# A change to a kernel

A Trainium2 kernel in raw Bass. Each change is traced through the code before it is run; then its result is given, and at the end why.

## The inputs

From the reference program:

~~~python
D_MODEL = 1024
BATCH = 1
SEQ = 512
DEPTH = 1
CHUNK = 64
Q_BLOCK = 64
ROPE_THETA = 500000.0
EPS = 1e-6
A_HEADS = 8
A_HEAD_DIM = 64
A_WIDTH = A_HEADS * A_HEAD_DIM
IDX_HEADS = 16
IDX_DIM = 64
TOPK_MAX = 256
B_HEADS = 4
B_HEAD_DIM = 128
B_WIDTH = B_HEADS * B_HEAD_DIM
CONV_WIDTH = 4
IN_SIZES = (
    A_WIDTH, A_WIDTH, A_WIDTH, A_WIDTH,
    IDX_HEADS * IDX_DIM, IDX_DIM, IDX_HEADS,
    B_WIDTH, B_WIDTH, B_WIDTH, B_WIDTH, B_WIDTH,
    B_HEADS, B_HEADS,
    D_MODEL, D_MODEL,
)
N_IN = sum(IN_SIZES)
kernel_name = 'hybrid_dsa_mlstm_gated_merge'
_drawn_inputs = setup_inputs
def setup_inputs(seed: int = 0) -> dict:
    key = jax.random.key(seed)
    ks = jax.random.split(key, 12)
    f32 = jnp.float32
    x = jax.random.normal(ks[0], (BATCH, SEQ, D_MODEL), f32)
    norm_g = 1.0 + 0.05 * jax.random.normal(ks[1], (DEPTH, D_MODEL), f32)
    w_in = jax.random.normal(ks[2], (DEPTH, D_MODEL, N_IN), f32) * D_MODEL ** -0.5
    conv_w = jax.random.normal(ks[3], (DEPTH, CONV_WIDTH, 2 * B_WIDTH), f32) * CONV_WIDTH ** -0.5
    conv_b = 0.02 * jax.random.normal(ks[4], (DEPTH, 2 * B_WIDTH), f32)
    b_igate = 0.1 * jax.random.normal(ks[5], (DEPTH, B_HEADS), f32)
    b_fgate = 3.0 + 3.0 * jax.random.uniform(ks[6], (DEPTH, B_HEADS), f32)
    head_norm_g = 1.0 + 0.05 * jax.random.normal(ks[7], (DEPTH, B_WIDTH), f32)
    w_branch_a = jax.random.normal(ks[8], (DEPTH, A_WIDTH, D_MODEL), f32) * A_WIDTH ** -0.5
    w_branch_b = jax.random.normal(ks[9], (DEPTH, B_WIDTH, D_MODEL), f32) * B_WIDTH ** -0.5
    w_out = jax.random.normal(ks[10], (DEPTH, D_MODEL, D_MODEL), f32) * D_MODEL ** -0.5
    final_norm_g = 1.0 + 0.05 * jax.random.normal(ks[11], (D_MODEL,), f32)
    return {'x': x, 'norm_g': norm_g, 'w_in': w_in, 'conv_w': conv_w, 'conv_b': conv_b,
            'b_igate': b_igate, 'b_fgate': b_fgate, 'head_norm_g': head_norm_g,
            'w_branch_a': w_branch_a, 'w_branch_b': w_branch_b, 'w_out': w_out,
            'final_norm_g': final_norm_g}
def setup_inputs(seed=0):
    import zlib
    import numpy as np
    out = dict(_drawn_inputs(seed))
    spreads = {}
    factors = {'conv_b': 8.0, 'b_igate': 8.0, 'head_norm_g': 3.752}
    for name, (base, spread) in spreads.items():
        noise = np.random.default_rng([zlib.crc32(name.encode()), seed]).standard_normal(out[name].shape)
        drawn = base * np.exp(spread * noise) if base else spread * noise
        out[name] = __import__('jax').numpy.asarray(drawn.astype(out[name].dtype))
    for name, factor in factors.items():
        out[name] = (out[name] * factor).astype(out[name].dtype)
    return out
~~~

## The kernel

This version passes the check below. Parts that the changes do not touch are left out, as marked.

~~~python
from contextlib import ExitStack
import concourse.bass as bass
from concourse import mybir
ALU = mybir.AluOpType
ACT = mybir.ActivationFunctionType
F32 = mybir.dt.float32
F32R = mybir.dt.float32r
I32 = mybir.dt.int32
P = 128
D_MODEL = 1024
SEQ = 512
CHUNK = 64
EPS = 1e-6
A_HEADS, A_DIM = 8, 64
IDX_HEADS, IDX_DIM = 16, 64
QUAD = 4
B_HEADS, B_DIM = 4, 128
CONV_WIDTH = 4
TOPK = min(256, SEQ // 4)
ROPE_THETA = 500000.0
ROT = A_DIM // 4
HALF = ROT // 2
WIDTH = 512
TILES = SEQ // P
KT = D_MODEL // P
KW = WIDTH // P
SIZES = (("aq", 512), ("ak", 512), ("av", 512), ("az", 512), ("iq", 1024), ("ik", 64), ("iw", 16),
         ("bq", 512), ("bk", 512), ("bv", 512), ("bz", 512), ("bo", 512), ("bi", 4), ("bf", 4),
         ("ga", 1024), ("gb", 1024))
COL = {}
N_IN = 0
# ... lines 32 to 34 left out
SMALL_A = IDX_DIM + IDX_HEADS
SMALL = SMALL_A + 2 * B_HEADS
GROUPS = ("iq0", "iq1", "aq", "ak", "bq", "bk", "bv", "av", "bo", "bz", "az")
GROUP_COL = {"iq0": COL["iq"], "iq1": COL["iq"] + WIDTH, **{n: COL[n] for n in GROUPS[2:]}}
CHAN_GROUPS = ("bq", "bk")
UNITS = [("small", 0)] + [(g, j) for g in GROUPS for j in ((3, 2, 1) if g in ("iq0", "iq1") else range(TILES))]
UNIT = {u: n for n, u in enumerate(UNITS)}
N_IQ = 6
STAGED = [u for u in UNITS if u[0] in ("iq0", "iq1", "aq", "ak")]
SLOT = 1024
N_SMALL_SLOTS = 1
GATE0 = N_SMALL_SLOTS + 4 * len(GROUPS)
OUT0 = GATE0 + 3 * KT
N_SLOTS = OUT0 + KT
POOL_ROUNDS = (1, 2)
WARM = 13
DVE_SLOTS = (0, 3, OUT0 + 2, OUT0 + 4, OUT0 + 6, OUT0 + 7)
RAW = 3
LAST_PLACE = OUT0 + KT - 2
LATE0 = OUT0 + KT - 3
SPLIT = 7
RELUS = 2
def group_slot(g):
    return N_SMALL_SLOTS + 4 * GROUPS.index(g)
SCORES = [(i, h) for i in (3, 2, 1) for h in range(IDX_HEADS)]
ATTN = [(i, h) for i in range(TILES) for h in range(A_HEADS)]
def first_quarter(g):
    return 4 * [u[0] for u in UNITS].index(g)
def score_place(s):
    return first_quarter("iq1") + 4 + (4 * s) // 5
def attn_place(s):
    return first_quarter("bo") + 7 + s
SPLIT_AT = {attn_place(A_HEADS * i - 6) if i else first_quarter("bo"): i for i in range(TILES)}
def plan():
    at = {}
    def put(p, *job):
        at.setdefault(p, []).append(job)
    first = {g: first_quarter(g) for g in GROUPS}
    put(first["iq0"], "small_tok")
    put(first["iq0"] + 3, "ik_chan")
    put(first["iq0"] + 8, "gate_rows", 1)
    put(first["iq0"] + 8, "gate_rows", 0)
    put(first["iq1"] + 3, "gate_cols")
    for n, u in enumerate(STAGED):
        put(4 * UNIT[u] + 4 + 2, "stage_chan", n)
    for s in range(len(SCORES)):
        put(score_place(s), "score", s)
    for h in range(B_HEADS):
        p = first["av"] + 4 * h
        put(p, "qk_b", h, 0)
        put(p + 1, "qk_b", h, 1)
        put(p + 2, "qk_b", h, 2)
        put(p + 3, "qk_b", h, 3)
        for i in range(TILES):
            put(p + 4 + i, "pv_b", h, i)
    for p in range(len(ATTN) + 4):
        q = attn_place(p)
        if p >= 6 and p % QUAD == 2:
            put(q, "pv_a", p // QUAD - 1)
        if 2 <= p < len(ATTN) + 2:
            put(q, "probs_chan", p - 2)
        if p < len(ATTN):
            put(q, "qk_a", p)
    for j in range(TILES):
        put(first["bz"] + 4 * j + 7, "out_b_chan", j)
        if j < TILES - 1:
            put(first["az"] + 4 * j + 6, "out_a_chan", j)
    return at, first
SIDE, FIRST = plan()
OUT_UNITS = [(i, s, slice(s * WIDTH, (s + 1) * WIDTH)) for i in range(TILES) for s in range(2)][:-1] + \
    [(TILES - 1, 1, slice(WIDTH, WIDTH + WIDTH // 2)), (TILES - 1, 2, slice(WIDTH + WIDTH // 2, 2 * WIDTH))]
SHARE = 640
OA_LO_AT = {first_quarter("az") + 4 * j + 8: j for j in range(TILES - 2)}
LAST_SIDE = ("out_a_chan", TILES - 1)
RING_OF = {"small_tok": "tr", "ik_chan": "tr", "gate_rows": "tr", "gate_cols": "tr", "stage_chan": "tr",
           "probs_chan": "tr", "out_a_chan": "tr", "out_b_chan": "tr",
           "score": "q", "qk_b": "q", "qk_a": "q", "pv_b": "o", "pv_a": "o"}
def fills():
    n = {"tr": 0, "q": 0, "o": 0}
    last = {}
    bank, before, order = {}, {}, {}
    for job in [job for p in sorted(SIDE) for job in SIDE[p]] + [LAST_SIDE]:
        order[job] = len(order)
        ring = RING_OF[job[0]]
        if job[0] == "pv_a" and ATTN[QUAD * job[1]][1]:
            bank[job] = bank[("pv_a", job[1] - 1)]
            before[job] = None
        else:
            bank[job] = n[ring] % 2
            before[job] = last.get((ring, bank[job]))
            n[ring] += 1
        last[(ring, bank[job])] = job
    return bank, before, order
BANK, BEFORE, ORDER = fills()
OUT_ORDER = sorted([("out_a_chan", j) for j in range(TILES)] + [("out_b_chan", j) for j in range(TILES)],
                   key=ORDER.get)
ROUNDS = TOPK // 8
def round_plan():
    at = {}
    start = score_place(IDX_HEADS - 1) + 1
    place = start
    for r in range(ROUNDS):
        at.setdefault(place, []).append((3, r))
        place += 4 if first_quarter("ak") <= place < first_quarter("bq") else 2
    pairs = place
    assert pairs > score_place(len(SCORES) - 1)
    for r in range(ROUNDS):
        at.setdefault(pairs + 3 * r, []).append((2, r))
        at.setdefault(pairs + 3 * r, []).append((1, r))
    return at
TOPK_AT = round_plan()
NO_KEY = -3.0e38
TAKEN = -3.3e38
BETWEEN = -3.15e38
MASKED = -1.0e30
ROOT_SEED = 0x5F3759DF
def hybrid_kernel(nc, x, norm_g, w_in, conv_w, conv_b, b_igate, b_fgate, head_norm_g,
                  w_branch_a, w_branch_b, w_out, final_norm_g, ident_d, rope_d, out):
    ctx = ExitStack()
    with ctx:
        def sem(name):
            return ctx.enter_context(nc.semaphore(name))
        top = [(nc.sbuf_base + 31) // 32 * 32]
        def zone(size):
            at = top[0]
            top[0] += size
            return at
        def at(name, shape, dt, offset):
            return nc.alloc_sbuf_tensor_at(name, shape, dt, offset=offset)
        z_hhi, z_hlo = zone(16384), zone(16384)
        z_raw = zone(RAW * 4096)
        z_whi, z_wlo = zone(SPLIT * 4096), zone(SPLIT * 4096)
        z_const = zone(3328)
        z_negm = zone(2048)
        z_norm_b = zone(2048)
        z_a = zone(18432)
        z_b = zone(6144)
        z_c = zone(16384)
        z_e = zone(8192)
        z_d = zone(8192)
        z_h = zone(12288)
        z_f = zone(16384)
        z_g1 = zone(8256)
        z_g2 = zone(8256)
        h_hi = at("h_hi", [P, KT, SEQ], F32R, z_hhi)
        h_lo = at("h_lo", [P, KT, SEQ], F32R, z_hlo)
        w_raw = at("w_raw", [P, RAW, SLOT], F32, z_raw)
        w_hi = at("w_hi", [P, SPLIT, SLOT], F32R, z_whi)
        w_lo = at("w_lo", [P, SPLIT, SLOT], F32R, z_wlo)
        o = [z_const]
        def const(name, shape, dt=F32):
            size = 4
            for n in shape[1:]:
                size *= n
            t = at(name, shape, dt, o[0])
            o[0] += (size + 31) // 32 * 32
            assert o[0] <= z_const + 3328
            return t
# ... lines 193 to 208 left out
        top8 = const("top8", [P, TILES, 8])
        neg_max = const("neg_max", [P, len(ATTN)])
        p_sum = const("p_sum", [P, len(ATTN)])
        p_rec = const("p_rec", [P, len(ATTN)])
        den = const("den", [P, TILES, B_HEADS])
        root_t = const("root_t", [P, TILES, B_HEADS])
# ... lines 215 to 222 left out
        neg_m_d = nc.dram_tensor("neg_m_d", (B_HEADS, SEQ), F32).ap()
        neg_m_all = at("neg_m_all", [P, B_HEADS, SEQ], F32, z_h + 4096)
        ik_hi = at("ik_hi", [P, SEQ], F32R, z_a + 10240)
        ik_lo = at("ik_lo", [P, SEQ], F32R, z_a + 12288)
        PACKED = P * TILES * (TILES + 1) // 2
        sp = at("sp", [P, 2, PACKED], F32, z_a)
        decay = at("decay", [P, 2, SEQ], F32, z_a + 10240)
        norm_b_row = at("norm_b_row", [P, WIDTH], F32, z_norm_b)
        oa_hi = at("oa_hi", [P, KW, SEQ], F32R, z_f)
        oa_lo = at("oa_lo", [P, KW, SEQ], F32R, z_f + 8192)
        gate_ring = [at("gate_ring0", [P, WIDTH], F32, z_a + 16384), at("gate_ring1", [P, WIDTH], F32, z_negm)]
        score = at("score", [P, 3, WIDTH], F32, z_b)
# ... lines 235 to 241 left out
        nm_row = at("nm_row", [B_HEADS, SEQ], F32, z_c + 10240)
        small_t = at("small_t", [P, TILES, ROT], F32, z_c + 12288)
        k_parts = at("k_parts", [P, 2, A_HEADS // 2, SEQ], F32R, z_c)
        m_hi = at("m_hi", [P, KT, SEQ], F32R, z_c)
        m_lo = at("m_lo", [P, KT, SEQ], F32R, z_d)
        q_a = at("q_a", [P, TILES, KW, P], F32, z_e)
        q_twice = at("q_twice", [P, 2, 2, A_HEADS // 2, P], F32R, z_f)
        q_lo = at("q_lo", [P, 2, 2, A_HEADS // 2, P], F32R, z_f + 8192)
        v_a = at("v_a", [P, TILES, WIDTH], F32, z_d)
        stage = at("stage", [P, 2, WIDTH], F32, z_h)
        conv_acc = at("conv_acc", [P, 2, SEQ], F32, z_h)
        probs = at("probs", [P, 2, SEQ], F32, z_h)
        probs_t = at("probs_t", [P, QUAD, SEQ], F32, z_h + 4096)
        gated = at("gated", [P, 2, WIDTH], F32, z_e)
        assert z_b == z_a + 18432
        w_late = [at(f"w_late{n}", [P, SLOT], F32, place)
                  for n, place in enumerate((z_a + 16384, z_a + 20480, z_h + 8192))]
        x_norm = at("x_norm", [P, TILES, D_MODEL], F32, z_f)
        iq_parts = at("iq_parts", [P, 2, IDX_HEADS // 2, 3 * P], F32R, z_f)
        assert z_g1 == z_f + 16384
        qk_b = at("qk_b", [P, 2 * B_HEADS, SEQ], F32, z_f)
        ob_hi = at("ob_hi", [P, KW, SEQ], F32R, z_a)
        ob_lo = at("ob_lo", [P, KW, SEQ], F32R, z_a + 8192)
        v_b = at("v_b", [P, TILES, B_HEADS, B_DIM + 1], F32, z_g1)
        o_at = at("o_at", [P, TILES, KW, P], F32, z_g1)
        cell = at("cell", [P, TILES, B_HEADS, B_DIM + 1], F32, z_g2)
        sig = at("sig", [P, 2, 2, WIDTH], F32, z_g1)
        prod = at("prod", [P, 2, 2, WIDTH], F32, z_g2)
        x_again = at("x_again", [P, TILES, D_MODEL], F32, z_hhi)
        final_row = at("final_row", [P, D_MODEL], F32, z_a + 8192)
        w_last = [at("w_last_hi", [P, SLOT], F32R, z_f), at("w_last_lo", [P, SLOT], F32R, z_f + 4096)]
        y_tok = at("y_tok", [P, 2, D_MODEL], F32, z_hlo)
        y_norm = at("y_norm", [P, 2, D_MODEL], F32, z_hlo + 8192)
        square = at("square", [P, 2, WIDTH], F32, z_g1)
        pj = [ctx.enter_context(nc.psum_tensor(f"pj{b}", [P, WIDTH], F32)) for b in range(2)]
        tr = [ctx.enter_context(nc.psum_tensor(f"tr{b}", [P, WIDTH], F32)) for b in range(2)]
        qb = [ctx.enter_context(nc.psum_tensor(f"qb{b}", [P, WIDTH], F32)) for b in range(2)]
        ob = [ctx.enter_context(nc.psum_tensor(f"ob{b}", [P, WIDTH], F32)) for b in range(2)]
        start_banks = [pj[0], pj[1], tr[0], tr[1], qb[0], qb[1], ob[0], ob[1]]
        BANKS = {"tr": tr, "q": qb, "o": ob}
        x_in = [sem(f"x_in{j}") for j in range(TILES)]
        const_in = sem("const_in")
        late_in = sem("late_in")
# ... lines 285 to 337 left out
        probs_made = sem("probs_made")
        probs_t_made = sem("probs_t_made")
        o_at_made = sem("o_at_made")
        oa_gated = sem("oa_gated")
        b_var_made = sem("b_var_made")
# ... lines 343 to 362 left out
        y_scaled = sem("y_scaled")
        y_scaled_act = sem("y_scaled_act")
        stored = [sem(f"stored{b}") for b in range(2)]
        dve_step = sem("dve_step")
        act_step = sem("act_step")
        pool_step = sem("pool_step")
        block = ctx.enter_context(nc.Block())
        def slot_pos(n):
            if n < GATE0:
                return n % SPLIT
            if n < OUT0:
                return (GATE0 + 3 * ((n - GATE0) // 3 % 2) + (n - GATE0) % 3) % SPLIT
            if n == LAST_PLACE:
                return SPLIT
            return (n - OUT0 + GATE0 + 6 - (n > LAST_PLACE)) % SPLIT
        def split_slot(n):
            p = slot_pos(n)
            return (w_last[0][:, :], w_last[1][:, :]) if p == SPLIT else (w_hi[:, p, :], w_lo[:, p, :])
        def raw_place(n):
            return n % RAW if n < LATE0 else RAW + n - LATE0
        def raw_slot(n):
            return w_raw[:, n % RAW, :] if n < LATE0 else w_late[n - LATE0][:, :]
        def slot_before(n):
            for m in range(n - 1, -1, -1):
                if slot_pos(m) == slot_pos(n):
                    return m
            return None
        def out_bank(m):
            return (len(UNITS) + 2 * KT + m) % 2
        def wait_lo(eng, n):
            if n in DVE_SLOTS:
                eng.wait_ge(lo_by_dve, DVE_SLOTS.index(n) + 1)
            else:
                eng.wait_ge(lo_by_pool, sum(1 for m in range(n + 1) if m not in DVE_SLOTS))
        def remainder(eng, n):
            if n in POOL_ROUNDS:
                eng.wait_ge(hi_by_pool, POOL_ROUNDS.index(n) + 1)
            else:
                eng.wait_ge(hi_made, sum(1 for m in range(n + 1) if m not in POOL_ROUNDS))
            m = slot_size(n)
            hi, lo = split_slot(n)
            eng.tensor_tensor(lo[:, 0:m], raw_slot(n)[:, 0:m], hi[:, 0:m].bitcast(F32), ALU.subtract).then_inc(lo_by_dve if n in DVE_SLOTS else lo_by_pool, 1)
        def slot_size(n):
            return KT * SMALL if n == 0 else SLOT
        def bank_of(job):
            return BANKS[RING_OF[job[0]]][BANK[job]]
        def wait_full(eng, job):
            eng.wait_ge(side_done, ORDER[job] + 1)
        def wait_read(eng, job):
            kind = job[0]
            if kind == "small_tok":
                eng.wait_ge(small_copied, 1)
            elif kind == "ik_chan":
                eng.wait_ge(ik_lo_made, 1)
            elif kind == "gate_rows":
                eng.wait_ge(rows_read, 2 - job[1])
            elif kind == "gate_cols":
                eng.wait_ge(gate_tok_made, 1)
            elif kind == "stage_chan":
                if STAGED[job[1]][0] == "aq":
                    eng.wait_ge(q_a_turned, job[1] - N_IQ + 1)
                else:
                    eng.wait_ge(part_lo_made, 2 * part_unit(job) + 2)
            elif kind == "score":
                eng.wait_ge(relu_made, job[1] + 1)
            elif kind == "qk_b":
                eng.wait_ge(sp_made, job[1] * TILES + job[2] + 1)
            elif kind == "pv_b":
                eng.wait_ge(cell_made, job[1] * TILES + job[2] + 1)
            elif kind == "qk_a":
                eng.wait_ge(z_made, job[1] + 1)
            elif kind == "probs_chan":
                eng.wait_ge(probs_t_made, job[1] + 1)
            elif kind == "pv_a":
                eng.wait_ge(o_at_made, ATTN[QUAD * job[1]][0] + 1)
            elif kind == "out_a_chan":
                eng.wait_ge(oa_gated, job[1] + 1)
            else:
                eng.wait_ge(o_lo, OUT_ORDER.index(job) + 1)
        def wait_unit_read(eng, u):
            if u >= len(UNITS) + 2 * KT:
                eng.wait_ge(y_added, u - len(UNITS) - 2 * KT + 1)
            elif u >= len(UNITS):
                eng.wait_ge(sig_made, u - len(UNITS) + 1)
            elif UNITS[u] in STAGED:
                eng.wait_ge(rotated, STAGED.index(UNITS[u]) + 1)
            elif UNITS[u][0] in CHAN_GROUPS:
                eng.wait_ge(conv_done, u - UNIT[("bq", 0)] + 1)
            elif UNITS[u][0] == "bo":
                eng.wait_ge(bo_scaled, UNITS[u][1] + 1)
            elif UNITS[u][0] in ("bz", "az"):
                eng.wait_ge(zt_made, u - UNIT[("bz", 0)] + 1)
            else:
                eng.wait_ge(unit_out, u + 1)
        def wait_slot_used(eng, n):
            if n < N_SMALL_SLOTS:
                eng.wait_ge(unit_full, 1)
            elif n < GATE0:
                g, q = divmod(n - N_SMALL_SLOTS, 4)
                if q < 3:
                    eng.wait_ge(slot_used, 3 * g + q + 1)
                else:
                    eng.wait_ge(unit_full, max(u for u, v in enumerate(UNITS) if v[0] == GROUPS[g]) + 1)
            elif n < OUT0:
                c, q = divmod(n - GATE0, 3)
                if q < 2:
                    eng.wait_ge(unit_full, len(UNITS) + 2 * c + q + 1)
                else:
                    eng.wait_ge(branch_full, 2 * c + 2)
        def part(job, e):
            g, j = STAGED[job[1]]
            same, other = slice(e * A_DIM, (e + 1) * A_DIM), slice((1 - e) * A_DIM, (2 - e) * A_DIM)
            src = bank_of(job)[same, :].rearrange("p (b t) -> p b t", t=P)
            if g == "ak":
                cols = slice(j * P, (j + 1) * P)
                return src, k_parts[same, e, :, cols], k_parts[other, e, :, cols]
            b0 = 0 if g == "iq0" else 4
            cols = slice((j - 1) * P, j * P)
            return src, iq_parts[same, e, b0:b0 + 4, cols], iq_parts[other, e, b0:b0 + 4, cols]
        def part_unit(job):
            return job[1] if job[1] < N_IQ else job[1] - TILES
        def unit_slots(u):
            g, j = UNITS[u]
            if g == "small":
                return []
            n = group_slot(g) + 4
            if g in ("iq0", "iq1"):
                return {3: [n, n + 1], 2: [n + 2], 1: [n + 3]}[j]
            if g == "az":
                return [n + j] if j < 3 else []
            return [n + j]
        def slots_quarter(u):
            if u == UNIT[("iq0", 3)]:
                return 0
            return 1 if u + 1 < len(UNITS) and UNITS[u + 1][0] != UNITS[u][0] else -1
        @block.sync
        def _(sp):
            w_in_k = w_in.rearrange("(k p) n -> p k n", p=P)
            wa_k = w_branch_a.rearrange("(k p) n -> p k n", p=P)
            wb_k = w_branch_b.rearrange("(k p) n -> p k n", p=P)
            x_t = x.rearrange("(t p) d -> p t d", p=P)
            for j in range(TILES):
                sp.dma_start(x_tok[:, j, :], x_t[:, j, :]).then_inc(x_in[j], 16)
            def load(n):
                r = raw_place(n)
                if RAW <= n < LATE0:
                    wait_lo(sp, n - RAW)
                raw = raw_slot(n)
                if n == 0:
# ... lines 512 to 514 left out
                    sp.dma_start(small[:, :, SMALL_A:SMALL], w_in_k[:, :, COL["bi"]:COL["bi"] + 2 * B_HEADS])\
                        .then_inc(raw_in[r], 16)
                elif n < GATE0:
                    g, q = divmod(n - N_SMALL_SLOTS, 4)
                    c = GROUP_COL[GROUPS[g]]
                    sp.dma_start(raw.rearrange("p (k n) -> p k n", n=WIDTH),
                                 w_in_k[:, 2 * q:2 * q + 2, c:c + WIDTH]).then_inc(raw_in[r], 16)
                elif n < OUT0:
                    c, q = divmod(n - GATE0, 3)
                    dst = raw.rearrange("p (k n) -> p k n", n=P)
                    if q < 2:
# ... lines 526 to 530 left out
                else:
                    k = n - OUT0
                    sp.dma_start(raw, w_out[k * P:(k + 1) * P, :]).then_inc(raw_in[r], 16)
            for n in range(LATE0):
                if n == OUT0:
                    wait_full(sp, LAST_SIDE)
                    for late in range(LATE0, N_SLOTS):
# ... lines 538 to 552 left out
                if n == group_slot("bo"):
                    sp.wait_ge(relu_used, len(SCORES))
                    sp.dma_start(norm_b_row[:, :], head_norm_g.partition_broadcast(P)).then_inc(norm_row_in, 16)
            wait_slot_used(sp, OUT0 - 2)
            sp.dma_start(x_again[:, :, :], x_t).then_inc(x_again_in, 16)
            sp.wait_ge(branch_full, 2 * KT)
# ... lines 559 to 565 left out
        def raw_count(n):
            def dmas(m):
                return 2 if m == 0 or (GATE0 <= m < OUT0 and (m - GATE0) % 3 == 2) else 1
            return 16 * sum(dmas(m) for m in range(n + 1) if raw_place(m) == raw_place(n))
        @block.gpsimd
        def _(pool):
            steps = [2]
            def step(ins):
                steps[0] += 1
                ins.then_inc(pool_step, 1)
                pool.wait_ge(pool_step, steps[0])
# ... lines 577 to 582 left out
            def side(p):
# ... lines 584 to 590 left out
                if p in SPLIT_AT:
                    i = SPLIT_AT[p]
                    for e in range(2):
# ... lines 594 to 596 left out
                        pool.tensor_tensor(q_lo[same, i % 2, e, :, :], q_a[same, i, :, :],
                                           hi.bitcast(F32), ALU.subtract).then_inc(q_lo_made, 1)
                        pool.wait_ge(q_lo_made, 2 * i + e + 1)
                for job in SIDE.get(p, []):
# ... lines 601 to 628 left out
            def gated_cell(j):
                ring = gated[:, j % 2, :].rearrange("p (h d) -> p h d", d=B_DIM)
                pool.wait_ge(zg_scaled, j + 1)
                pool.wait_ge(b_normed, j + 1)
                pool.tensor_tensor(ring, ring, cell[:, j, :, 0:B_DIM], ALU.mult).then_inc(gated_b_made, 1)
            for u, (g, j) in enumerate(UNITS):
# ... lines 635 to 646 left out
                if (g, j) == ("bq", 0):
                    wait_full(pool, ("score", len(SCORES) - 1))
                    pool.memset(v_b[:, :, :, B_DIM:B_DIM + 1], 1.0).then_inc(v_ones_made, 1)
                if g == "bz":
# ... lines 651 to 667 left out
        def _(act):
            steps = [0]
            def link(ins):
                steps[0] += 1
                ins.then_inc(act_step, 1)
                act.wait_ge(act_step, steps[0])
# ... lines 674 to 684 left out
            def round_slot(n):
                act.wait_ge(raw_in[raw_place(n)], raw_count(n))
                if n == LAST_PLACE:
                    act.wait_ge(branch_full, 2 * KT - 1)
                elif slot_before(n) is not None:
                    wait_slot_used(act, slot_before(n))
                m = slot_size(n)
                act.activation(split_slot(n)[0][:, 0:m], raw_slot(n)[:, 0:m], ACT.Copy).then_inc(hi_made, 1)
# ... lines 693 to 700 left out
            def job_side(job):
                kind = job[0]
                if kind == "ik_chan":
                    wait_full(act, job)
                    act.activation(ik_hi[:, :], bank_of(job)[:, :], ACT.Copy).then_inc(ik_hi_made, 1)
                elif kind == "small_tok":
                    act.wait_ge(gate_in, 1)
# ... lines 708 to 719 left out
                elif kind == "stage_chan":
# ... lines 721 to 723 left out
                    for e in range(2):
                        src, hi, _ = part(job, e)
                        act.activation(hi, src, ACT.Copy).then_inc(part_hi_made, 1)
                elif kind == "score":
                    s = job[1]
# ... lines 729 to 766 left out
            def evacuate(u):
# ... lines 768 to 779 left out
                elif g in CHAN_GROUPS:
                    b = j + (0 if g == "bq" else B_HEADS)
                    if b == 0:
                        wait_full(act, ("stage_chan", len(STAGED) - 1))
                        act.wait_ge(late_in, 16 * 5)
                    if b >= 2:
# ... lines 786 to 800 left out
            def split_queries(i):
                if i == 0:
                    wait_full(act, ("qk_b", B_HEADS - 1, TILES - 1))
                if i >= 2:
                    wait_full(act, ("qk_a", A_HEADS * (i - 1) - 1))
                act.wait_ge(q_a_turned, i + 1)
                for e in range(2):
# ... lines 808 to 814 left out
            def normalise(j):
                if j == 0:
                    act.wait_ge(b_shift, 1)
                for h in range(B_HEADS):
                    c = cell[:, j, h, 0:B_DIM]
                    ins = act.activation(c, c, ACT.Identity, scale=b_rstd[:, j, h:h + 1], bias=b_mean_neg[:, j, h:h + 1])
                ins.then_inc(b_normed, 1)
            def silu_conv(b):
                act.wait_ge(conv_done, b + 1)
                act.activation(qk_b[:, b, :], conv_acc[:, b % 2, :], ACT.Silu).then_inc(qk_b_ready, 1)
# ... lines 825 to 886 left out
        def _(dve):
            steps = [0]
            def link(ins):
                steps[0] += 1
                ins.then_inc(dve_step, 1)
                dve.wait_ge(dve_step, steps[0])
# ... lines 893 to 906 left out
            def rotate_from_bank(dst, src, cos, sin):
                heads = src.rearrange("p h (a d) -> p h a d", d=HALF)
                dve.tensor_tensor(heads[:, :, 2:4, :], heads[:, :, 1::-1, :],
                                  sin.rearrange("p h (a d) -> p h a d", d=HALF), ALU.mult)
                link(dve.tensor_tensor(dst[..., 0:ROT], src[..., 0:ROT], cos, ALU.mult))
                return dve.tensor_tensor(dst[..., 0:ROT], src[..., ROT:2 * ROT], dst[..., 0:ROT], ALU.add)
            def rotate(dst, src, tmp, cos, sin):
                link(dve.tensor_tensor(tmp[..., 0:HALF], src[..., HALF:ROT], sin[..., 0:HALF], ALU.mult))
                link(dve.tensor_tensor(tmp[..., HALF:ROT], src[..., 0:HALF], sin[..., HALF:ROT], ALU.mult))
                link(dve.tensor_tensor(dst[..., 0:ROT], src[..., 0:ROT], cos, ALU.mult))
                return dve.tensor_tensor(dst[..., 0:ROT], dst[..., 0:ROT], tmp, ALU.add)
            def absolute(dst, src):
                return dve.scalar_tensor_tensor(out=dst, in0=src, scalar=-1.0, in1=src, op0=ALU.mult, op1=ALU.max)
# ... lines 920 to 936 left out
            def forget_log():
                dve.wait_ge(gate_ln, 1)
                dve.tensor_tensor(gate_l[:, :, B_HEADS:], gate_l[:, :, B_HEADS:], gate_t[:, :, :], ALU.subtract)\
                    .then_inc(gate_logs, 1)
# ... lines 941 to 974 left out
            def top_round(i, r):
                w = (i + 1) * P
                acc = score[:, i - 1, 0:w]
                link(dve.max(top8[:, i, :], acc))
                link(dve.match_replace(acc, top8[:, i, :], acc, TAKEN))
                if r == ROUNDS - 1:
                    link(dve.tensor_scalar(acc, acc, BETWEEN, MASKED, ALU.is_gt, ALU.mult))
            def conv(b):
                u = UNIT[("bq", 0)] + b
                dve.wait_ge(unit_out, u + 1)
                for t in range(CONV_WIDTH - 1):
                    late = CONV_WIDTH - 1 - t
                    acc = conv_acc[:, b % 2, late:SEQ]
                    ins = dve.scalar_tensor_tensor(
                        out=acc, in0=pj[u % 2][:, 0:SEQ - late],
                        scalar=conv_w_col[:, b, t:t + 1], in1=acc, op0=ALU.mult, op1=ALU.add)
                    if t < CONV_WIDTH - 2:
                        link(ins)
                ins.then_inc(conv_done, 1)
            def packed(j):
                return P * (TILES * j - j * (j - 1) // 2)
            def job_side(job):
# ... lines 997 to 1001 left out
                elif kind == "gate_cols":
                    wait_full(dve, job)
                    dve.tensor_copy(gate_tok[:, :, :, :].rearrange("p a t h -> p (a t h)"),
                                    bank_of(job)[:, 0:2 * TILES * B_HEADS]).then_inc(gate_tok_made, 1)
                elif kind == "ik_chan":
                    dve.wait_ge(ik_hi_made, 1)
                    dve.tensor_tensor(ik_lo[:, :], bank_of(job)[:, :], ik_hi[:, :].bitcast(F32), ALU.subtract)\
                        .then_inc(ik_lo_made, 1)
                elif kind == "stage_chan" and STAGED[job[1]][0] != "aq":
                    for e in range(2):
                        src, hi, lo = part(job, e)
                        dve.wait_ge(part_hi_made, 2 * part_unit(job) + e + 1)
                        dve.tensor_tensor(lo, src, hi.bitcast(F32), ALU.subtract).then_inc(part_lo_made, 1)
                elif kind == "score":
                    score_step(job)
                elif kind == "qk_b":
# ... lines 1018 to 1021 left out
                    dve.wait_ge(decay_cut, e + 1)
                    if h >= 2 and j == 0:
                        wait_full(dve, ("pv_b", h - 2, TILES - 1))
                    dve.scalar_tensor_tensor(out=sp[:, h % 2, packed(j):packed(j) + w], in0=bank_of(job)[:, 0:w],
                                             scalar=float(B_DIM) ** -0.5, in1=decay[:, e % 2, 0:w],
                                             op0=ALU.mult, op1=ALU.mult).then_inc(sp_made, 1)
                elif kind == "qk_a":
                    s = job[1]
                    i, h = ATTN[s]
                    w = (i + 1) * P
                    mask = mask0 if i == 0 else score[:, i - 1, 0:w]
                    wait_full(dve, job)
                    if s >= 2:
                        wait_full(dve, ("probs_chan", s - 2))
                    dve.tensor_tensor_reduce(out=probs[:, s % 2, 0:w], in0=bank_of(job)[:, 0:w], in1=mask,
                                             scale=-float(A_DIM) ** -0.5, scalar=3.0e38, op0=ALU.add, op1=ALU.min,
                                             accum_out=neg_max[:, s:s + 1]).then_inc(z_made, 1)
                elif kind == "probs_chan":
                    s = job[1]
                    w = (ATTN[s][0] + 1) * P
                    wait_full(dve, job)
                    if s >= QUAD:
                        wait_full(dve, ("pv_a", s // QUAD - 1))
                    dve.tensor_copy(probs_t[:, s % QUAD, 0:w], bank_of(job)[:, 0:w]).then_inc(probs_t_made, 1)
                elif kind == "pv_a":
                    i, h = ATTN[QUAD * job[1]]
                    if h == A_HEADS - QUAD:
                        s = i * A_HEADS
                        dve.wait_ge(probs_made, s + A_HEADS)
                        link(dve.reciprocal(p_rec[:, s:s + A_HEADS], p_sum[:, s:s + A_HEADS]))
                        wait_full(dve, job)
                        dve.tensor_copy(o_at[:, i, :, :], bank_of(job)[:, :].rearrange("p (b t) -> p b t", t=P))\
                            .then_inc(o_at_made, 1)
                elif kind in ("out_a_chan", "out_b_chan"):
                    j = job[1]
                    src = bank_of(job)[:, :].rearrange("p (b t) -> p b t", t=P)
                    if kind == "out_a_chan":
                        dve.wait_ge(o_at_made, j + 1)
                        wait_full(dve, job)
                        dve.scalar_tensor_tensor(out=o_at[:, j, :, :], in0=src, scalar=0.5, in1=o_at[:, j, :, :],
                                                 op0=ALU.mult, op1=ALU.mult).then_inc(oa_gated, 1)
                    else:
                        dve.wait_ge(o_hi, OUT_ORDER.index(job) + 1)
                        dve.scalar_tensor_tensor(
                            out=ob_lo[:, :, j * P:(j + 1) * P], in0=src, scalar=0.5,
                            in1=ob_hi[:, :, j * P:(j + 1) * P].bitcast(F32), op0=ALU.mult, op1=ALU.subtract)\
                            .then_inc(o_lo, 1)
            def oa_remainder(j):
                dve.wait_ge(oa_gated, j + 1)
                dve.wait_ge(o_hi, TILES + j + 1)
                dve.tensor_tensor(oa_lo[:, :, j * P:(j + 1) * P], o_at[:, j, :, :],
                                  oa_hi[:, :, j * P:(j + 1) * P].bitcast(F32), ALU.subtract).then_inc(o_lo, 1)
            def cell_scale():
                wait_read(dve, ("pv_b", B_HEADS - 1, TILES - 1))
                dve.wait_ge(en_made, 1)
                link(absolute(den[:, :, :], cell[:, :, :, B_DIM]))
                link(dve.tensor_tensor(den[:, :, :], den[:, :, :], en_m[:, :, :], ALU.max))
                link(dve.reciprocal(den[:, :, :], den[:, :, :]))
            def unit(u):
                g, j = UNITS[u]
                if g in ("iq0", "iq1", "aq", "ak"):
                    n = STAGED.index((g, j))
                    dve.wait_ge(unit_out, u + 1)
                    st = stage[:, n % 2, :].rearrange("p (h d) -> p h d", d=A_DIM)
                    src = pj[u % 2][:, :].rearrange("p (h d) -> p h d", d=A_DIM)
                    cos = rope[:, j, 0, :].unsqueeze(1).to_broadcast([P, A_HEADS, ROT])
                    sin = rope[:, j, 1, :].unsqueeze(1).to_broadcast([P, A_HEADS, ROT])
                    rotate_from_bank(st, src, cos, sin).then_inc(rotated, 1)
                    if n == 0:
# ... lines 1091 to 1103 left out
                elif g in ("bz", "az"):
                    n = 4 * ("bo", "bz", "az").index(g) + j
                    m = n - 4
                    dve.wait_ge(gate_t_made, n + 1)
# ... lines 1108 to 1170 left out
            for m, (i, piece, cols) in enumerate(OUT_UNITS):
                width = cols.stop - cols.start
                if cols.stop == D_MODEL:
# ... lines 1174 to 1176 left out
                    dve.tensor_scalar(out_ms[:, i:i + 1], out_sq[:, i, 0:1], 1.0 / D_MODEL, EPS, ALU.mult, ALU.add)\
                        .then_inc(y_ms, 1)
                dve.wait_ge(unit_full, len(UNITS) + 2 * KT + m + 1)
                if piece == 0 and i >= 2:
                    dve.wait_ge(y_scaled, i - 1)
# ... lines 1182 to 1196 left out
        def _(pe):
            def three(bank, a, b, first, last):
                (a_hi, a_lo), (b_hi, b_lo) = a, b
                pe.matmul(bank, a_hi, b_hi, start=first, stop=False)
                pe.matmul(bank, a_hi, b_lo, start=False, stop=False)
                return pe.matmul(bank, a_lo, b_hi, start=False, stop=last)
            def w_part(n, a, b):
                hi, lo = split_slot(n)
                return hi[:, a:b], lo[:, a:b]
            def h_part(k, a, b):
                return h_hi[:, k, a:b], h_lo[:, k, a:b]
# ... lines 1208 to 1217 left out
            def side(job):
# ... lines 1219 to 1236 left out
                elif kind == "gate_cols":
                    pe.wait_ge(rows_ready, 1)
                    for a, row in enumerate((a_row, nm_row)):
                        for j in range(TILES):
                            c = (a * TILES + j) * B_HEADS
# ... lines 1242 to 1248 left out
                elif kind == "score":
# ... lines 1250 to 1254 left out
                    if s in (0, 8, 24, 40):
                        wait_read(pe, ("stage_chan", STAGED.index(("iq0" if h < 8 else "iq1", i))))
                    queries = iq_parts[:, h % 2, h // 2, (i - 1) * P:i * P]
                    pe.matmul(bank[:, 0:w], queries, ik_hi[:, 0:w], start=True, stop=False)
# ... lines 1259 to 1265 left out
                elif kind == "pv_b":
                    h, i = job[1:]
                    wait_read(pe, ("qk_b", h, i))
                    if h == 0 and i == 0:
                        pe.wait_ge(v_ones_made, 1)
                        pe.wait_ge(relu_used, len(SCORES))
                    for j in range(i + 1):
                        c = P * (TILES * j - j * (j - 1) // 2) + (i - j) * P
                        ins = pe.matmul(bank[:, 0:B_DIM + 1], sp[:, h % 2, c:c + P], v_b[:, j, h, :],
                                        start=(j == 0), stop=(j == i))
                elif kind == "qk_a":
                    s = job[1]
                    i, h = ATTN[s]
                    w = (i + 1) * P
                    if s == 0:
                        wait_read(pe, ("stage_chan", len(STAGED) - 1))
                        pe.wait_ge(q_lo_zeroed, 2)
                    if h == 0:
                        pe.wait_ge(q_doubled, 2 * (i + 1))
                        pe.wait_ge(q_lo_made, 2 * (i + 1))
                    e, b = h % 2, h // 2
                    pe.matmul(bank[:, 0:w], q_twice[:, i % 2, e, b, :], k_parts[:, e, b, 0:w], start=True, stop=False)
                    ins = pe.matmul(bank[:, 0:w], q_lo[:, i % 2, e, b, :], k_parts[:, e, b, 0:w], start=False, stop=True)
                elif kind == "probs_chan":
                    s = job[1]
                    pe.wait_ge(probs_made, s + 1)
                    for j in range(ATTN[s][0] + 1):
                        ins = pe.transpose(bank[:, j * P:(j + 1) * P], probs[:, s % 2, j * P:(j + 1) * P], ident[:, :])
                elif kind == "pv_a":
                    s = QUAD * job[1]
                    i, h = ATTN[s]
                    wait_read(pe, ("probs_chan", s + QUAD - 1))
                    for d in range(0, QUAD, 2):
                        b = (h + d) // 2
                        for j in range(i + 1):
                            for e in range(2):
                                same = slice(e * A_DIM, (e + 1) * A_DIM)
                                head = h + d + e
                                ins = pe.matmul(bank[same, b * P:(b + 1) * P], v_a[:, j, head * A_DIM:(head + 1) * A_DIM],
                                                probs_t[:, d + e, j * P:(j + 1) * P], start=(j == 0), stop=(j == i),
                                                tile_position=(0, e * A_DIM))
                elif kind in ("out_a_chan", "out_b_chan"):
                    pe.wait_ge(gated_a_made if kind == "out_a_chan" else gated_b_made, job[1] + 1)
                    ring = gated[:, OUT_ORDER.index(job) % 2, :]
                    for b in range(KW):
                        ins = pe.transpose(bank[:, b * P:(b + 1) * P], ring[:, b * P:(b + 1) * P], ident[:, :])
                ins.then_inc(side_done, 1)
            for u, (g, j) in enumerate(UNITS):
                bank = pj[u % 2]
                if u >= 2:
                    wait_unit_read(pe, u - 2)
                if g == "small":
# ... lines 1318 to 1342 left out
            for c in range(KT):
                for s in range(2):
                    u = len(UNITS) + 2 * c + s
                    n = GATE0 + 3 * c + s
                    wait_unit_read(pe, u - 2)
                    wait_lo(pe, n)
                    for k in range(KT):
                        ins = three(pj[u % 2][:, :], w_part(n, k * P, (k + 1) * P), h_part(k, 0, SEQ), k == 0, k == KT - 1)
                    ins.then_inc(unit_full, 1)
                    if c == 0 and s == 0:
                        side(LAST_SIDE)
                n = GATE0 + 3 * c + 2
                wait_lo(pe, n)
                if c == 0:
                    pe.wait_ge(o_lo, 2 * TILES)
                for s, (hi, lo) in enumerate(((ob_hi, ob_lo), (oa_hi, oa_lo))[::-1]):
                    if c >= 2:
                        pe.wait_ge(sig_used, 2 * (c - 2) + s + 1)
                    bank = (qb if s == 0 else ob)[c % 2]
                    for k in range(KW):
                        ins = three(bank[:, :], w_part(n, (s * KW + k) * P, (s * KW + k + 1) * P),
                                    (hi[:, k, :], lo[:, k, :]), k == 0, k == KW - 1)
                    ins.then_inc(branch_full, 1)
            def out_part(m, ks):
                i, piece, cols = OUT_UNITS[m]
                if 0 in ks:
                    wait_unit_read(pe, len(UNITS) + 2 * KT + m - 2)
                t = slice(i * P, (i + 1) * P)
                bank = pj[out_bank(m)][:, 0:cols.stop - cols.start]
                for k in ks:
                    if m == 0:
                        pe.wait_ge(m_lo_made, k + 1)
                        wait_lo(pe, OUT0 + k)
                    ins = three(bank, (m_hi[:, k, t], m_lo[:, k, t]), w_part(OUT0 + k, cols.start, cols.stop),
                                k == 0, k == KT - 1)
# ... lines 1378 to 1385 left out
_INS = ["x", "norm_g", "w_in", "conv_w", "conv_b", "b_igate", "b_fgate", "head_norm_g",
        "w_branch_a", "w_branch_b", "w_out", "final_norm_g"]
def _rope_table():
    import numpy as np
    inv = np.float32(ROPE_THETA) ** (-(np.arange(HALF, dtype=np.float32) * np.float32(2.0) / np.float32(ROT)))
    ang = np.arange(SEQ, dtype=np.float32)[:, None] * inv.astype(np.float32)[None, :]
    cos, sin = np.cos(ang), np.sin(ang)
    return np.stack([np.concatenate([cos, cos], 1), np.concatenate([-sin, sin], 1)], 1).astype(np.float32)
def kernel(**inputs):
# ... lines 1395 to 1399 left out
    def give(name, a):
        arrays[name] = a
        args.append(nc.dram_tensor(name, a.shape, mybir.dt.from_np(a.dtype), kind="ExternalInput").ap())
# ... lines 1403 to 1413 left out
    args.append(nc.dram_tensor("out_0", (SEQ, D_MODEL), F32, kind="ExternalOutput").ap())
# ... lines 1415 to 1418 left out
~~~

## The check

Each version is built for the chip and then run in the instruction-level simulator with its race detector on. The run must end, and the outputs must be finite and agree with the reference within bounds. A version can fail by a data race, a semaphore race, a deadlock, NaN or inf, wrong values, a read of memory that it has not written, or a refusal by the build. The simulator fills memory that was never written with NaN and refuses most reads of bytes that still belong to an earlier tile. The race detector takes semaphore waits and drains, with what follows from them, as order. Queue order serves between TensorE's matmuls and transposes, except in the row-tile case below; on another engine it does not order a compute instruction's write after an earlier compute instruction's read, whatever the distance. It also counts as data races, when nothing orders them, two engines on one PSUM bank and 32-partition quadrant, reads included; two matmuls from different row tiles of one tiling mode into one bank and quadrant; and two Pool instructions in which different Q7 cores both read or both write the same 16 partitions, the cores being counted from each operand's start partition. A wait on an engine's compute instruction covers its earlier compute instructions. Most reads of SBUF or PSUM bytes last written under another tensor's name are refused, padding included.

## Change 1, to the kernel above

~~~diff
--- before.py
+++ after.py
@@ -13,7 +13,6 @@
 EPS = 1e-6
 A_HEADS, A_DIM = 8, 64
 IDX_HEADS, IDX_DIM = 16, 64
-QUAD = 4
 B_HEADS, B_DIM = 4, 128
 CONV_WIDTH = 4
 TOPK = min(256, SEQ // 4)
@@ -51,8 +50,9 @@
 DVE_SLOTS = (0, 3, OUT0 + 2, OUT0 + 4, OUT0 + 6, OUT0 + 7)
 RAW = 3
 LAST_PLACE = OUT0 + KT - 2
+EXTRA = (LAST_PLACE, OUT0 + 3, OUT0 + 7)
 LATE0 = OUT0 + KT - 3
-SPLIT = 7
+SPLIT = 6
 RELUS = 2
 def group_slot(g):
     return N_SMALL_SLOTS + 4 * GROUPS.index(g)
@@ -89,8 +89,8 @@
             put(p + 4 + i, "pv_b", h, i)
     for p in range(len(ATTN) + 4):
         q = attn_place(p)
-        if p >= 6 and p % QUAD == 2:
-            put(q, "pv_a", p // QUAD - 1)
+        if p >= 6 and p % A_HEADS == 2:
+            put(q, "pv_a", p // A_HEADS - 1)
         if 2 <= p < len(ATTN) + 2:
             put(q, "probs_chan", p - 2)
         if p < len(ATTN):
@@ -116,7 +116,7 @@
     for job in [job for p in sorted(SIDE) for job in SIDE[p]] + [LAST_SIDE]:
         order[job] = len(order)
         ring = RING_OF[job[0]]
-        if job[0] == "pv_a" and ATTN[QUAD * job[1]][1]:
+        if job[0] == "pv_a" and ATTN[A_HEADS * job[1]][1]:
             bank[job] = bank[("pv_a", job[1] - 1)]
             before[job] = None
         else:
@@ -164,6 +164,7 @@
         z_hhi, z_hlo = zone(16384), zone(16384)
         z_raw = zone(RAW * 4096)
         z_whi, z_wlo = zone(SPLIT * 4096), zone(SPLIT * 4096)
+        z_p = zone(8192)
         z_const = zone(3328)
         z_negm = zone(2048)
         z_norm_b = zone(2048)
@@ -251,7 +252,7 @@
         stage = at("stage", [P, 2, WIDTH], F32, z_h)
         conv_acc = at("conv_acc", [P, 2, SEQ], F32, z_h)
         probs = at("probs", [P, 2, SEQ], F32, z_h)
-        probs_t = at("probs_t", [P, QUAD, SEQ], F32, z_h + 4096)
+        probs_t = [at(f"probs_t{n}", [P, A_HEADS // 2, SEQ], F32, place) for n, place in enumerate((z_h + 4096, z_p))]
         gated = at("gated", [P, 2, WIDTH], F32, z_e)
         assert z_b == z_a + 18432
         w_late = [at(f"w_late{n}", [P, SLOT], F32, place)
@@ -269,7 +270,8 @@
         prod = at("prod", [P, 2, 2, WIDTH], F32, z_g2)
         x_again = at("x_again", [P, TILES, D_MODEL], F32, z_hhi)
         final_row = at("final_row", [P, D_MODEL], F32, z_a + 8192)
-        w_last = [at("w_last_hi", [P, SLOT], F32R, z_f), at("w_last_lo", [P, SLOT], F32R, z_f + 4096)]
+        w_extra = [[at(f"w_extra{n}_{part}", [P, SLOT], F32R, place + size) for part, size in (("hi", 0), ("lo", 4096))]
+                   for n, place in enumerate((z_f, z_h, z_e))]
         y_tok = at("y_tok", [P, 2, D_MODEL], F32, z_hlo)
         y_norm = at("y_norm", [P, 2, D_MODEL], F32, z_hlo + 8192)
         square = at("square", [P, 2, WIDTH], F32, z_g1)
@@ -372,12 +374,12 @@
                 return n % SPLIT
             if n < OUT0:
                 return (GATE0 + 3 * ((n - GATE0) // 3 % 2) + (n - GATE0) % 3) % SPLIT
-            if n == LAST_PLACE:
-                return SPLIT
-            return (n - OUT0 + GATE0 + 6 - (n > LAST_PLACE)) % SPLIT
+            if n in EXTRA:
+                return SPLIT + EXTRA.index(n)
+            return (n - OUT0 + GATE0 - (n > EXTRA[1])) % SPLIT
         def split_slot(n):
             p = slot_pos(n)
-            return (w_last[0][:, :], w_last[1][:, :]) if p == SPLIT else (w_hi[:, p, :], w_lo[:, p, :])
+            return (w_extra[p - SPLIT][0][:, :], w_extra[p - SPLIT][1][:, :]) if p >= SPLIT else (w_hi[:, p, :], w_lo[:, p, :])
         def raw_place(n):
             return n % RAW if n < LATE0 else RAW + n - LATE0
         def raw_slot(n):
@@ -434,7 +436,7 @@
             elif kind == "probs_chan":
                 eng.wait_ge(probs_t_made, job[1] + 1)
             elif kind == "pv_a":
-                eng.wait_ge(o_at_made, ATTN[QUAD * job[1]][0] + 1)
+                eng.wait_ge(o_at_made, ATTN[A_HEADS * job[1]][0] + 1)
             elif kind == "out_a_chan":
                 eng.wait_ge(oa_gated, job[1] + 1)
             else:
@@ -454,6 +456,8 @@
                 eng.wait_ge(zt_made, u - UNIT[("bz", 0)] + 1)
             else:
                 eng.wait_ge(unit_out, u + 1)
+        def turned(head):
+            return probs_t[head // (A_HEADS // 2)][:, head % (A_HEADS // 2), :]
         def wait_slot_used(eng, n):
             if n < N_SMALL_SLOTS:
                 eng.wait_ge(unit_full, 1)
@@ -487,14 +491,14 @@
                 return []
             n = group_slot(g) + 4
             if g in ("iq0", "iq1"):
-                return {3: [n, n + 1], 2: [n + 2], 1: [n + 3]}[j]
+                return {3: [n, n + 1], 2: [], 1: [n + 2, n + 3]}[j]
             if g == "az":
-                return [n + j] if j < 3 else []
-            return [n + j]
+                return ([n], [n + 1], [], [n + 2])[j]
+            return ([n], [n + 1], [], [n + 2, n + 3])[j]
         def slots_quarter(u):
             if u == UNIT[("iq0", 3)]:
                 return 0
-            return 1 if u + 1 < len(UNITS) and UNITS[u + 1][0] != UNITS[u][0] else -1
+            return 1 if u + 1 == len(UNITS) or UNITS[u + 1][0] != UNITS[u][0] else -1
         @block.sync
         def _(sp):
             w_in_k = w_in.rearrange("(k p) n -> p k n", p=P)
@@ -1040,12 +1044,12 @@
                     s = job[1]
                     w = (ATTN[s][0] + 1) * P
                     wait_full(dve, job)
-                    if s >= QUAD:
-                        wait_full(dve, ("pv_a", s // QUAD - 1))
-                    dve.tensor_copy(probs_t[:, s % QUAD, 0:w], bank_of(job)[:, 0:w]).then_inc(probs_t_made, 1)
+                    if s >= A_HEADS:
+                        wait_full(dve, ("pv_a", s // A_HEADS - 1))
+                    dve.tensor_copy(turned(s % A_HEADS)[:, 0:w], bank_of(job)[:, 0:w]).then_inc(probs_t_made, 1)
                 elif kind == "pv_a":
-                    i, h = ATTN[QUAD * job[1]]
-                    if h == A_HEADS - QUAD:
+                    i, h = ATTN[A_HEADS * job[1]]
+                    if h == A_HEADS - A_HEADS:
                         s = i * A_HEADS
                         dve.wait_ge(probs_made, s + A_HEADS)
                         link(dve.reciprocal(p_rec[:, s:s + A_HEADS], p_sum[:, s:s + A_HEADS]))
@@ -1292,17 +1296,17 @@
                     for j in range(ATTN[s][0] + 1):
                         ins = pe.transpose(bank[:, j * P:(j + 1) * P], probs[:, s % 2, j * P:(j + 1) * P], ident[:, :])
                 elif kind == "pv_a":
-                    s = QUAD * job[1]
+                    s = A_HEADS * job[1]
                     i, h = ATTN[s]
-                    wait_read(pe, ("probs_chan", s + QUAD - 1))
-                    for d in range(0, QUAD, 2):
+                    wait_read(pe, ("probs_chan", s + A_HEADS - 1))
+                    for d in range(0, A_HEADS, 2):
                         b = (h + d) // 2
                         for j in range(i + 1):
                             for e in range(2):
                                 same = slice(e * A_DIM, (e + 1) * A_DIM)
                                 head = h + d + e
                                 ins = pe.matmul(bank[same, b * P:(b + 1) * P], v_a[:, j, head * A_DIM:(head + 1) * A_DIM],
-                                                probs_t[:, d + e, j * P:(j + 1) * P], start=(j == 0), stop=(j == i),
+                                                turned(head)[:, j * P:(j + 1) * P], start=(j == 0), stop=(j == i),
                                                 tile_position=(0, e * A_DIM))
                 elif kind in ("out_a_chan", "out_b_chan"):
                     pe.wait_ge(gated_a_made if kind == "out_a_chan" else gated_b_made, job[1] + 1)
~~~

### Trace

1. Hunks in order.
- `QUAD` goes; `A_HEADS` takes its place in `plan`, `fills`, `wait_read` and the DVE and PE jobs.
- `EXTRA = (LAST_PLACE, OUT0 + 3, OUT0 + 7)` is new; `SPLIT` goes from 7 to 6.
- `pv_a` becomes one job per token tile instead of two.
- `z_p = zone(8192)` is added. `probs_t` becomes two tensors, at `z_h + 4096` and `z_p`.
- `w_last` becomes `w_extra`, three hi/lo pairs at `z_f`, `z_h` and `z_e`.
- `slot_pos` and `split_slot` get new positions for the output slots.
- `turned(head)` is added. `unit_slots` and `slots_quarter` move the rounding places.

2. Space. `z_whi` and `z_wlo` fall from 2*7*4096 = 57344 to 2*6*4096 = 49152 bytes. `z_p` adds 8192, so the total is unchanged and `z_const` onward keep their addresses.

3. Does the merged `pv_a` appear for every tile? `p % 8 == 2` and `p >= 6` give p = 10, 18, 26, 34 and jobs 0, 1, 2, 3; the loop runs to 35. These were the places of the old second halves, so `o_at_made` keeps its places. At p = 10, PE waits for `probs_chan` 7, placed at p = 9. DVE copies `probs_chan` 8 only after `wait_full(dve, ("pv_a", 0))`, and `pv_a` is put ahead of `probs_chan` at that place. No cycle is seen.

4. PSUM of `pv_a`. `ATTN[A_HEADS * job[1]][1]` is always 0, so the "o" banks alternate. Sixteen `pv_b` fills come first, so `pv_a` 0 takes bank 0 behind `pv_b` (3, 2), and `pv_a` 1 takes bank 1 behind (3, 3). In one bank all j of one b end before the next b starts. The Trainium skill's PSUM page says that a first matmul clears written-bits, not data, so finished columns stay. The two e halves write different quadrants. The condition `h == A_HEADS - A_HEADS` is h == 0, which always holds.

5. `probs_t`. Heads 0 to 3 lie at `z_h + 4096` to `z_h + 12288`, as before. Heads 4 to 7 lie in `z_p`, which has no other printed user. PE reads the widths that DVE wrote, under the same names, so this closes.

6. Group slots with `SPLIT = 6`. Slot n follows n - 6.
- Slot 5 has no predecessor; slot 6 follows slot 0, and `unit_full` 1 covers it. Slots 7 and 8 follow slots 1 and 2, needing `slot_used` 1 and 2 in the last unit of iq0, where they are now placed.
- For a middle group, aq: slots 13 and 14 follow 7 and 8 of iq1; slots 15 and 16 follow 9 and 10 of aq itself, so they go to j = 3.
- For az: 45 and 46 follow 39 and 40 of bz; 47 follows 41, in the last unit, and `slots_quarter` now returns 1 there.
The loops that consume these lists are partly left out. The printed counts show no cycle.

7. Gate and output positions. GATE0 = 45, OUT0 = 69, LATE0 = 74, EXTRA = (75, 72, 76). Gate chunks alternate positions 3, 4, 5 and 0, 1, 2. Output: 69→3, 70→4, 71→5, 72→extra 1, 73→48 % 6 = 0, 74→1, 75→extra 0, 76→extra 2. The predecessors are 63, 64, 65, 66 and 67 for 69, 70, 71, 73 and 74, all covered by `wait_slot_used`.

8. Extra 0, slot 75 at `z_f`: the bytes and the wait `branch_full, 2 * KT - 1` are unchanged. Branch s = 0 of each chunk reads `oa`, so 15 means that the last `oa` read is over.

9. Extras 1 and 2 have no `slot_before`, so `round_slot` has only the raw wait for them. Does that cover the earlier owners? SP executes `wait_full(sp, LAST_SIDE)` at n == OUT0, before loading 72 and 76, and ACT waits for those loads. All side jobs are thus complete: `gated` and `q_a` at `z_e`, and `stage`, `probs` and `probs_t[0]` at `z_h`, have been read. That covers the past owners, but a later owner must be sought too.

10. Later owners of `z_e` and `z_h`. The zones run `z_c` 16384, `z_e` 8192, `z_d` 8192, `z_h` 12288. `m_hi = at("m_hi", [P, KT, SEQ], F32R, z_c)` needs 8*512*4 = 16384 bytes and fits `z_c`. `m_lo = at("m_lo", [P, KT, SEQ], F32R, z_d)` also needs 16384 bytes, while `z_d` is 8192. So `m_lo` runs from `z_d` through `z_h + 8192`: chunks k = 0..3 lie in `z_d`, k = 4..7 in `z_h` to `z_h + 8192`. This also fits `w_late[2]` starting at `z_h + 8192`.

11. `w_extra1_hi` is `z_h` to `z_h + 4096`, the bytes of `m_lo[:, 4:6]`. `w_extra1_lo` is `z_h + 4096` to `z_h + 8192`, the bytes of `m_lo[:, 6:8]`. Are the lifetimes disjoint? `out_part` has `pe.wait_ge(m_lo_made, k + 1)` and multiplies `m_lo[:, k, t]` with `w_part(OUT0 + k, ...)`. For every later m it needs all eight `m_lo` chunks and slot 72 at once. Both must be live through the output phase, so the overlap is total.

12. How is it met first? The writer of `m_lo` lies in left-out lines. Chunk 7 must follow the matmuls of c = 7. Slot 72 is rounded by ACT with only the raw wait, and its remainder is written by Pool after `hi_made` alone; neither waits for `m_lo_made`. On PE, k = 3 of m = 0 needs only `m_lo_made` 4 and the remainder of slot 72, and m = 1 adds no wait for `m_lo_made`, so the read of the upper half of `w_extra1_lo` in m = 1 is not ordered against the write of `m_lo[:, 7]`. Nor do the printed lines order the writes of slot 72 with those of `m_lo` chunks 4 to 7. These are unordered accesses to the same SBUF bytes.

13. Slot 76 at `z_e`: `m_hi` ends exactly at `z_e` and `m_lo` begins after it, so no collision there. `w_late[2]` at `z_h + 8192` is clear of `w_extra1_lo` too.

14. Weighing. The `pv_a` merge and the six-slot ring close on the printed lines. The second extra slot lies on the upper half of `m_lo`, with both live together, so no schedule gives a correct result. The forecast is a data race between slot 72's parts and `m_lo`. A refused read under the other name, or wrong values, would follow if the race were not reported first.

Verdict before the run: it fails with a data race (chance of passing: 3 in 100).

### Result

The version read memory that it had not written, or went out of bounds.

~~~text
RuntimeError: Attempt to read data for sbuf tensor m_lo_105 (id: 62) accessed memory that's potentially conflicting with
  - w_extra1_hi_133 (line 163, 
~~~

## Trying a fix

Steps 10 to 12 found it: the refused read of `m_lo_105` (id 62) conflicts with `w_extra1_hi_133`, created at line 163; the text is cut there. Slot 72 needs 8192 bytes free through the output phase. `z_p`, dead after `pv_a` 3, supplies exactly that.

~~~diff
--- before.py
+++ after.py
@@ -272,5 +272,5 @@
         final_row = at("final_row", [P, D_MODEL], F32, z_a + 8192)
         w_extra = [[at(f"w_extra{n}_{part}", [P, SLOT], F32R, place + size) for part, size in (("hi", 0), ("lo", 4096))]
-                   for n, place in enumerate((z_f, z_h, z_e))]
+                   for n, place in enumerate((z_f, z_p, z_e))]
         y_tok = at("y_tok", [P, 2, D_MODEL], F32, z_hlo)
         y_norm = at("y_norm", [P, 2, D_MODEL], F32, z_hlo + 8192)
~~~

Only `probs_t[1]` is printed as another owner of `z_p`. PE reads it last in `pv_a` 3, before `LAST_SIDE`, which SP awaits before loading slot 72; ACT awaits that load and Pool awaits ACT. The total space is unchanged. Slot 76 at `z_e` stays clear of `m_hi` and `m_lo`. The remaining risk is a left-out owner of `z_e`, or a left-out rounding order that clashes with six positions. A pass is more likely than not. Chance of passing: 80 in 100.

The patched version passed the check.

The pass confirms that the pair at `z_p` has no conflicting owner in this schedule, left-out lines included, and that the six positions and slot 76 at `z_e` hold there; the patched version was not run on a chip. The patch cures the fault: it separates two buffers that live together, adds no wait, takes back no other part of the change and leaves the space total as it was.

## Why change 1 failed

The deciding rule is the check's: most reads of bytes last written under another tensor's name are refused, and the message shows the read of `m_lo` among them. `m_lo` and slot 72 are both needed in the output phase, so once they share bytes no order of their writes can satisfy the later reads of both.

Before the change, slot 72 took one of the seven ring positions, in `w_hi` and `w_lo`, and in the output phase no other printed tensor lay in the upper half of `m_lo`; the earlier users of `z_h`, such as `probs`, were done by then.

A chip would be harmed (not run): by the code's addresses one operand overwrites the other while both are needed.

The trace in hindsight. Steps 10 and 11 reached the cause. Step 12's "These are unordered accesses" went beyond the printed lines, and the ranking in step 14 went wrong: "The forecast is a data race". It was assumed that the race report precedes the refused read. The check's rule on names applies on every order: slot 72 and `m_lo` are both read in full over the output units, so whichever was written last on a shared byte, a later read of the other there is refused. A race report needed missing order, and the writer of `m_lo` was unprinted. The certain fault should have ranked above the possible one, giving a refused read as the forecast.

Step 12's "needs only `m_lo_made` 4 and the remainder of slot 72" leaves out the printed `wait_unit_read(pe, len(UNITS) + 2 * KT + m - 2)`, which for m = 0 waits for `sig_made` 15 at k = 0. Step 12 is right that Pool writes slot 72's remainder "after `hi_made` alone". `DVE_SLOTS` is (0, 3, 71, 73, 75, 76), so 72 is Pool's, and `remainder` waits on `hi_made`; the raw load is covered through that. The claimed race itself is neither shown nor excluded by the runs. The patched version bears out step 9 for the past owners of `z_e`, and steps 3 to 7 on the merge and the ring.

To carry over. When a buffer moves to a reused zone, size every tensor based in the zones before it as well, since one may run past the end of its own zone. If two tensors live at once share bytes, weigh this check's refused read by name ahead of a race that depends on unprinted order.
